# A change to a kernel

A Trainium2 kernel in raw Bass. Each change is traced through the code before it is run; then its result is given, and at the end why.

## The inputs

From the reference program:

~~~python
D_MODEL = 2048
BATCH = 1
SEQ = 256
DEPTH = 2
HEAD_DIM = 128
MIX_WIDTH = 2048
Q_BLOCK = 128
ROPE_THETA = 10000.0
EPS = 1e-6
MASKED = -1e30
FORCED = 1e9
NSA_HEADS = 8
NSA_KV_GROUPS = 2
NSA_CMP_LEN = 32
NSA_CMP_STRIDE = 16
NSA_CMP_HIDDEN = 256
NSA_SEL_LEN = 64
NSA_SEL_TOPN = 16
NSA_WINDOW = 512
DIFF_HEADS = 4
DIFF_QK_DIM = 64
DIFF_V_DIM = 128
DSA_HEADS = 12
DSA_KV_HEADS = 4
IDX_HEADS = 16
IDX_DIM = 64
DSA_TOPK_MAX = 256
MEM_HEADS = 4
MEM_LEN = 256
EVEN_SPLITS = (
    NSA_HEADS * HEAD_DIM,
    6 * NSA_KV_GROUPS * HEAD_DIM,
    NSA_HEADS * 3,
    NSA_HEADS * HEAD_DIM,
    DIFF_HEADS * 2 * DIFF_QK_DIM,
    DIFF_HEADS * 2 * DIFF_QK_DIM,
    DIFF_HEADS * DIFF_V_DIM,
    DIFF_HEADS * DIFF_V_DIM,
    MEM_HEADS * HEAD_DIM,
    MEM_HEADS * HEAD_DIM,
)
EVEN_IN = sum(EVEN_SPLITS)
ODD_IN = sum(ODD_SPLITS)
DEPTH_2 = 1
POOL_WIDTH = 1024
POOL_WINDOWS = (2, 4, 8, 16)
POOL_GROUPS = len(POOL_WINDOWS)
POOL_GROUP = POOL_WIDTH // POOL_GROUPS
def setup_inputs(seed=0):
    out = dict(first_inputs(seed))
    for name, value in second_inputs(seed + 1).items():
        if name != "x":
            out[name + "_2"] = value
    return out
def setup_inputs(seed=0):
    import zlib
    import numpy as np
    out = dict(_drawn_inputs(seed))
    spreads = {}
    factors = {'norm_gain': 3.049,
     'mem_norm_gain': 8.0,
     'mem_qk_gain': 8.0,
     'nsa_qk_gain': 8.0,
     'diff_qk_gain': 5.539,
     'diff_lambda': 7.103,
     'diff_subln_gain': 6.381,
     'dsa_qk_gain': 8.0,
     'g_mix_2': 4.806,
     'g_cross_2': 8.0,
     'g_mem_2': 8.0,
     'g_ffn_2': 64.0,
     'g_final_2': 7.839}
    for name, (base, spread) in spreads.items():
        noise = np.random.default_rng([zlib.crc32(name.encode()), seed]).standard_normal(out[name].shape)
        drawn = base * np.exp(spread * noise) if base else spread * noise
        out[name] = __import__('jax').numpy.asarray(drawn.astype(out[name].dtype))
    for name, factor in factors.items():
        out[name] = (out[name] * factor).astype(out[name].dtype)
    return out
~~~

## The kernel

This version passes the check below. Parts that the changes do not touch are left out, as marked.

~~~python
import math
from contextlib import ExitStack
import concourse.bass as bass
from concourse import mybir
import numpy as np
F32 = mybir.dt.float32
F32R = mybir.dt.float32r
BF16 = mybir.dt.bfloat16
I32 = mybir.dt.int32
U32 = mybir.dt.uint32
ALU = mybir.AluOpType
ACT = mybir.ActivationFunctionType
AX = mybir.AxisListType.X
P = 128
D = 2048
S = 256
NT = S // P
KC = D // P
DH = 128
# ... lines 20 to 22 left out
RAW = 4
COLS = 512
# ... lines 25 to 28 left out
OI, OZ, OM, ODD_IN = 2560, 3664, 5200, 6224
# ... lines 30 to 41 left out
    out["rope128"] = tiled(rot(t, 64, 10000.0))
# ... lines 43 to 75 left out
def build_in(nc, A, out, ctx):
    def sb(name, shape, dt=F32):
        return ctx.enter_context(nc.sbuf_tensor(name, shape, dt))
    def sem(name):
        return ctx.enter_context(nc.semaphore(name))
    ps = ctx.enter_context(nc.psum_tensor("ps", [P, 8, 512], F32))
# ... lines 82 to 84 left out
    hT_hi, hT_lo = hT[:, :, 0], hT[:, :, 1]
# ... lines 86 to 91 left out
    work = sb("work", [P, WORK])
# ... lines 93 to 97 left out
    small = sb("small", [P, 256])
    def W(off, *shape):
        n = int(np.prod(shape))
        assert off + n <= WORK, (off, shape)
        v = work[:, off:off + n]
        if len(shape) == 2:
            v = v.rearrange("p (a b) -> p a b", a=shape[0])
        elif len(shape) == 3:
            v = v.rearrange("p (a b c) -> p a b c", a=shape[0], b=shape[1])
        return v
# ... lines 108 to 111 left out
    evac_act = sem("evac_act")
    evac_dve = sem("evac_dve")
# ... lines 114 to 116 left out
    norm_r = sem("norm_r")
# ... lines 118 to 125 left out
    sq_ready = sem("sq_ready")
    sq_free = sem("sq_free")
# ... lines 128 to 153 left out
    x_in = sem("x_in")
    fin_in = sem("fin_in")
    fin_sum = sem("fin_sum")
    fin_var = sem("fin_var")
# ... lines 158 to 163 stand in the diff
    comp_mm = sem("comp_mm")
    comp_soft = sem("comp_soft")
    comp_exp = sem("comp_exp")
    comp_turned = sem("comp_turned")
# ... lines 168 to 185 left out
    class Gemm:
        def __init__(self, w, c0, c1, dst, step=COLS, order=(0, 1, 2, 3)):
            self.step, self.order = step, order
            self.first = len(items) // 4
            self.dst = dst
            self.widths = []
            self.act0, self.dve0 = evacs[-1]
            self.adds = dst is None
            for c in range(c0, c1, step):
# ... lines 195 to 197 left out
                for j in order if c == c0 else range(4):
                    at = 4 * KC // 4 * P * c + j * P * 4 * n
                    items.append(Item(w[at:at + P * 4 * n].rearrange("(p x) -> p x", p=P), (4, n)))
    class OutGemm:
        def __init__(self, w, parts, columns):
            self.first, self.parts = len(items) // 4, parts
            self.act0, self.dve0 = evacs[-1]
            self.steps = [[(j, c, j == part[0], j == part[-1]) for c in cols for j in part]
                          for part, cols in zip(parts, columns)]
            for j, c, _, _ in self.steps[0] + self.steps[1]:
                at = 4 * KC // 4 * P * COLS * c + j * P * 4 * COLS
                items.append(Item(w[at:at + P * 4 * COLS].rearrange("(p x) -> p x", p=P), (4, COLS)))
# ... lines 210 to 220 left out
    A_PROJ = W(11520, NT, 3608)
    AQT, AKT = W(4096, 8, S), W(6144, 4, S)
    RAWT, WINDOWS = W(10240, 4, S), Y[:, :, 0:1024]
    SCR = 18736
# ... lines 225 to 230 stand in the diff
        return A[f"{name}.{k}"]
    g_memkv = [None, None]
    g_m = [None, None]
    g_out = [None, None]
# ... lines 235 to 250 left out
    g_c = Gemm(part("odd_w", 0), 0, OI, C_PROJ)
# ... lines 252 to 255 left out
    g_out2 = OutGemm(part("w_out_2", 0), ((0, 1), (2, 3)), ((0, 1, 2, 3), (0, 1, 2, 3)))
    XKV = W(4096, NT, 1024)
    XQ = W(6144, NT, 512)
    MIXT, WPOOL, POOLM = W(12288, 8, S), W(14336, 8, S), W(16384, 8, S)
# ... lines 260 to 288 left out
    class Turn:
        def __init__(self, blocks, split=False, dve_only=False):
            self.first, self.blocks, self.split = len(turn_counts) - 1, blocks, split
            for b, (_, outs) in enumerate(blocks):
# ... lines 293 to 296 left out
                elif (self.first + b) % 2 == 0 and not dve_only:
# ... lines 298 to 300 left out
    def head_turn(srcs, dst, scale=None):
# ... lines 302 to 326 left out
    def heads_of(t, c0, n, dh=DH):
        return [t[:, :, c0 + h * dh:c0 + (h + 1) * dh] for h in range(n)]
    def plain_units(n_heads, qT, kT, vs, dst, mask=None, causal_keys=False, kind="plain", gate=None):
        us = []
        for t in range(NT):
            for h in range(0, n_heads, 2):
                us.append(dict(tile=t, nk=(t + 1) if causal_keys else NT, kind=kind,
# ... lines 334 to 336 left out
                               dst=dst(t, h), gate=None if gate is None else gate(t, h)))
# ... lines 338 to 480 left out
    def _(sp):
# ... lines 482 to 484 left out
        for n in range(n_static):
# ... lines 486 to 492 left out
            dst = raw[:, n % RAW, 0:it.size]
            sp.dma_start(dst, it.src).then_inc(landed[n % RAW], 16)
# ... lines 495 to 520 left out
    AT_RAW, AT_K, AT_K_ROOTS, AT_K_HEADS = 13, 17, 19, 20
    AT_B_SQUARES, AT_B_ROOTS, AT_B_HEADS, AT_B_TURN, AT_B, AT_BLK = 24, 26, 27, 31, 35, 36
    AT_CH, AT_SUB, AT_SUB_ROOTS, AT_SUB_HEADS, AT_KCN, AT_ROWS = 47, 48, 49, 50, 49, 52
    AT_CMP, AT_CMP_ROOTS, AT_CMP_HEADS, AT_KCT, AT_GATES, AT_QK = 51, 54, 55, 57, 58, 60
# ... lines 525 to 531 stand in the diff
            self.sq = 0
            self.pairs = 0
            self.hands = 0
        def done(self, ins):
# ... lines 536 to 538 left out
        def meet(self):
            self.arrive()
            self.wait_all()
# ... lines 542 to 546 left out
        def begin(self, g):
            self.slot, self.base = -1, g if isinstance(g, int) else 4 * g.first
        def until(self, slot):
            while self.slot < slot:
                yield
        def meet_at(self, slot):
            self.arrive()
            yield from self.until(slot)
            self.wait_all()
        def pair_at(self, slot):
            self.pairs += 1
            self.eng.drain().then_inc(both, 1)
            yield from self.until(slot)
            self.eng.wait_ge(both, 2 * self.pairs)
# ... lines 561 to 569 left out
        def side(self, program, n):
            if program is not None:
                self.slot = n - self.base
                next(program, None)
        def rest(self, program):
            self.slot = 10 ** 6
# ... lines 576 to 578 left out
    def _(pe):
        st = Steps(pe, None)
        turns = {}
        def turn_pair(name):
# ... lines 583 to 597 left out
            if name in ("x1", "x2"):
                pe.wait_ge(evac_dve, g_out[name == "x2"].dve0 + 4 + pair + 1)
            if name == "x3":
                pe.wait_ge(evac_dve, g_out2.dve0 + 8)
            next(steps)
            turns[name][1] += 1
        def gemm(g, side=None, turned=None, turning=None):
            n_full = sum(w == g.step for w in g.widths)
            def group(i, q, width, turned=None, turning=None, order=(0, 1, 2, 3)):
                par = (g.first + q) % 2
                for j in range(4):
# ... lines 609 to 612 left out
                    for k in range(4):
                        c = 4 * order[j] + k
                        for t in range(NT):
                            o = ps[:, 2 * par + t, 0:width]
                            hi, lo = hT_hi[:, c, t * P:(t + 1) * P], hT_lo[:, c, t * P:(t + 1) * P]
# ... lines 618 to 627 left out
                    if side is not None:
                        st.side(side, 4 * (g.first + i) + j)
            def emptied(i):
                if not isinstance(i, int) or g.dve0 + i - 1 > 0:
                    if not g.adds:
                        pe.wait_ge(evac_act, i + (g.act0 - 1))
                    pe.wait_ge(evac_dve, i + (g.dve0 - 1))
            pairs = n_full // 2 if n_full >= 4 and side is None and not turned and not turning else 0
            if pairs:
                first = 0
                if g.dve0 < 3:
# ... lines 639 to 650 left out
        def out_part(g, p, rows=None, ahead=0, turning=None, side=None):
# ... lines 652 to 655 left out
            for m, (j, c, begins, ends) in enumerate(steps):
                n = first + m
                if begins:
                    pe.wait_ge(evac_act, g.act0 - (n_sum == 0))
# ... lines 660 to 665 stand in the diff
                        o = ps[:, 2 * ((g.first + n_sum) % 2) + t, :]
                        hi, lo = hT_hi[:, 4 * j + k, t * P:(t + 1) * P], hT_lo[:, 4 * j + k, t * P:(t + 1) * P]
                        wh, wl = w_hi[:, n % 2, k * COLS:(k + 1) * COLS], w_lo[:, n % 2, k * COLS:(k + 1) * COLS]
                        pe.matmul(o, hi, wh, start=begins and k == 0, stop=False)
# ... lines 670 to 696 left out
        def scores(n):
# ... lines 698 to 701 left out
            for i in range(2):
                o = ps[:, u["bank"], i * w:(i + 1) * w]
                if u["mask"] is not None:
# ... lines 705 to 764 left out
        def cross_side():
            yield
            pe.wait_ge(evac_act, g_xk.act0 + 1)
            pe.wait_ge(evac_dve, g_xk.dve0 + 1)
# ... lines 769 to 781 left out
        def cmp_gemm(side):
            for j in range(2):
                pe.wait_ge(evac_act, cmp_act0 - 1 + j)
                pe.wait_ge(evac_dve, cmp_dve0 - 1 + j)
# ... lines 786 to 800 left out
        def first_side():
            yield from memory_side(0)
            yield from st.until(AT_RAW)
            pe.wait_ge(evac_act, g_akv.act0 + 1)
            pe.wait_ge(evac_dve, g_akv.dve0 + 1)
# ... lines 806 to 816 left out
            pe.wait_ge(evac_act, cmp_act0 + 2)
# ... lines 818 to 880 left out
        def index_side():
            yield from memory_side(1)
            yield from st.until(AT_TURN + 1)
# ... lines 884 to 887 left out
            yield from st.until(AT_SCORES)
# ... lines 889 to 918 left out
        pe.wait_ge(evac_dve, g_out[0].dve0 + 4)
# ... lines 920 to 926 left out
        gemm(g_c, side)
# ... lines 928 to 938 left out
        st.begin(g_in2)
        gemm(g_in2, side, turned="x2")
        st.rest(side)
        st.meet()
# ... lines 943 to 952 stand in the diff
        st.rest(side)
        st.meet()
        out_part(g_out2, 1, rows="y2", ahead=2, turning=("mem2", (3, 5, 6)))
        gemm(g_xk, turned="mem2")
# ... lines 957 to 968 left out
        for j in range(4):
            n = 4 * co_first + j
            pe.wait_ge(lo_done, n + 1)
            for t in range(NT):
                o = ps[:, 2 * (j % 2) + t, :]
                if j >= 2 and t == 0:
                    pe.wait_ge(evac_dve, co_dve0 + j - 1)
                for k in range(4):
                    hi, lo = hT_hi[:, k, t * P:(t + 1) * P], hT_lo[:, k, t * P:(t + 1) * P]
# ... lines 978 to 986 left out
        pe.wait_ge(evac_dve, co_dve0 + 4)
        scaled_pair(0)
        scaled_pair(1)
        def key_scores(g):
            if g == 0:
                turned(plan["sk"])
            pe.wait_ge(evac_act, pq_act0 + g + 1)
            pe.wait_ge(evac_dve, pq_dve0 + g + 1)
# ... lines 995 to 1003 left out
        for g in range(4):
            if g >= 2:
                pe.wait_ge(evac_act, pq_act0 + g - 1)
                pe.wait_ge(evac_dve, pq_dve0 + g - 1)
            for j in range(4):
# ... lines 1009 to 1012 left out
                for k in range(4):
                    for c in range(4):
# ... lines 1015 to 1019 left out
                        pe.matmul(o, w_hi[:, n % 2, a:a + P], hT_hi[:, kc], start=first, stop=False,
# ... lines 1021 to 1142 left out
    SS, RR, NEG, RSUM, RINV, LAMC, M8 = 0, 64, 132, 140, 148, 156, 168
# ... lines 1144 to 1146 left out
    def hv(ap, h):
        return ap.rearrange("p (h d) -> p h d", h=h)
    def head_jobs(t, c0, n, dh, g, scale=1.0, rope=True, step=None):
# ... lines 1150 to 1152 left out
    SCALE = DH ** -0.5
# ... lines 1154 to 1159 left out
    ROPE_A = W(24240, NT, 256)
    J_c = head_jobs(C_PROJ, 0, 12, DH, 0, SCALE, step=6) + head_jobs(C_PROJ, 1536, 4, DH, 1)
    ROPE = ROPE_A
    ROPE64 = W(23440, NT, 128)
    ROPE_IN = W(14496, NT, 256)
    ROPE64_IN = W(21632, NT, 128)
    @block.scalar
    def _(act):
        st = Steps(act, act_step)
# ... lines 1169 to 1171 left out
        def load(dst, src):
            act.dma_start(dst, src).then_inc(late_in, 16)
            late[0] += 16
        def loaded():
            act.wait_ge(late_in, late[0])
        def split(q, s, size):
# ... lines 1178 to 1180 left out
            act.activation(w_hi[:, s % 2, 0:size], raw[:, s, 0:size], ACT.Copy).then_inc(hi_done, 1)
# ... lines 1182 to 1198 left out
        def gemm(g, side=None, turned=None, turning=None, rows=None):
            def evac(i):
# ... lines 1201 to 1204 left out
                dst = g.dst[1 + i][:, 0, 0:w] if isinstance(g.dst, tuple) else g.dst[:, 0, i * g.step:i * g.step + w]
                act.wait_ge(norm_r, norms[0])
                act.activation(dst, ps[:, 2 * par, 0:w], ACT.Copy, scale=sm(NR)).then_inc(evac_act, 1)
# ... lines 1208 to 1221 left out
        def out_part(g, p, rows=None, fore=0, turning=None, side=None):
# ... lines 1223 to 1235 left out
        def norm_part(rows, slot, short):
            for t in range(NT):
                if slot == (0 if short else 1 + t):
                    act.activation(Y[:, t], rows[:, t], ACT.Square, accum_out=sm(NSUM + t)).then_inc(norm_sum, 1)
                    norms[0] += t
            if slot == (2 if short else 4):
# ... lines 1242 to 1246 left out
        def turn_steps(T):
            for b, (srcs, outs) in enumerate(T.blocks):
                n = T.first + b
                if T.split:
                    act.wait_ge(turn_ready, n + 1)
                    for hi, lo, (c0, c1), gain in outs:
                        act.activation(hi, ps[:, 4 + n % 4, c0:c1], ACT.Copy,
                                       scale=1.0 if gain is None else gain).then_inc(turn_act, 1)
                elif n % 2 == 0:
                    act.wait_ge(turn_ready, n + 1)
                    for dst, (r0, r1), (c0, c1), scale in outs:
                        src = ps[r0:r1, 4 + n % 4, c0:c1]
                        if len(dst.shape) == 3:
                            src = src.rearrange("p (a b) -> p a b", a=dst.shape[1])
                        act.activation(dst, src, ACT.Copy, scale=scale or 1.0).then_inc(turn_act, 1)
# ... lines 1262 to 1266 left out
        def attend_steps(T):
            N = len(T.units)
            lag = 2 if T.aside and T.rework else 1
            for r in range(N + lag):
# ... lines 1271 to 1281 left out
                if r >= lag:
# ... lines 1283 to 1285 left out
                    act.wait_ge(t_ready, n + 1)
                    if n >= 2:
                        act.wait_ge(o_ready, n - 1)
                    pt = 6 if T.aside else 6 + n % 2
# ... lines 1290 to 1301 stand in the diff
                sqs[0] += 1
                if j % 2 == 1:
                    yield
        def qk(jobs, tables=(), mid=None, end=None):
            for _ in squares(jobs):
# ... lines 1307 to 1309 left out
            for dst, src in tables:
                load(dst, src)
            tot = sum(j[1] for j in jobs)
            act.activation(sm(SS, tot), sm(SS, tot), ACT.Sqrt)
            if mid:
                mid()
# ... lines 1316 to 1322 left out
        def gain_rows(pairs):
            for slot, ap in pairs:
                load(gsm[:, slot, 0:ap.shape[-1]], ap.partition_broadcast(P))
        def keys_side():
            act.wait_ge(evac_dve, g_memkv[1].dve0 + 2)
            yield from squares(J_mk)
            yield from st.until(AT_MK_ROOTS - 1)
            yield from st.pair_at(AT_MK_ROOTS)
            tot = sum(j[1] for j in J_mk)
            act.activation(sm(SS, tot), sm(SS, tot), ACT.Sqrt)
            yield from st.pair_at(AT_MK_HEADS)
            yield from st.pair_at(AT_MK_TURN)
# ... lines 1335 to 1340 left out
        def memory_side(l):
            loaded()
            act.wait_ge(evac_dve, g_m[l].dve0 + 2)
            yield from squares(J_mq)
            yield from st.pair_at(AT_MEM_ROOTS)
            tot = sum(j[1] for j in J_mq)
            act.activation(sm(SS, tot), sm(SS, tot), ACT.Sqrt)
            if l == 0:
# ... lines 1349 to 1351 left out
                load(LAM.rearrange("p a b -> p (a b)"),
                     A["diff_lambda"][0].rearrange("a b -> (a b)").partition_broadcast(P))
                load(ROPE64, A["rope64"])
                load(ROPE_A, A["rope128"])
                load(PET, A["pe_t"])
                load(W2, A["cmp_w2"])
                load(ROPE_C, A["rope_cmp"])
                load(VIS, A["cmp_vis"])
            yield from st.pair_at(AT_MEM_HEADS)
            silu(M_PROJ[:, :, 512:1024])
            loaded()
            yield from st.pair_at(AT_MEM_TURN)
# ... lines 1364 to 1369 left out
        def block(m):
            if m >= 2:
                act.wait_ge(item_used, 4 * cmp_first + m - 1)
            act.activation(c_hi[:, m % 2], WINDOWS[:, m // 4, m % 4 * S:(m % 4 + 1) * S], ACT.Copy).then_inc(blk_hi, 1)
        def first_side():
# ... lines 1375 to 1381 left out
            act.wait_ge(evac_dve, g_akv.dve0 + 3)
# ... lines 1383 to 1389 left out
            act.wait_ge(evac_dve, g_b.dve0 + 2)
# ... lines 1391 to 1429 left out
            yield from st.pair_at(AT_CMP)
            yield from squares(J_cmp_aq)
            yield from st.until(AT_CMP_ROOTS - 1)
            yield from st.pair_at(AT_CMP_ROOTS)
            tot = sum(j[1] for j in J_cmp_aq)
            act.activation(sm(SS, tot), sm(SS, tot), ACT.Sqrt)
# ... lines 1436 to 1439 left out
            yield from st.pair_at(AT_CMP_HEADS)
# ... lines 1441 to 1443 left out
            act.wait_ge(evac_dve, g_gz.dve0 + 3)
# ... lines 1445 to 1449 left out
        def compressed(r):
# ... lines 1451 to 1453 left out
            if r == 6:
                act.wait_ge(comp_mm, 2)
                act.activation(PCT, ps[:, 3, 0:2 * P].rearrange("p (t k) -> p t k", t=NT), ACT.Copy
# ... lines 1457 to 1464 left out
        def pool_side():
# ... lines 1466 to 1473 left out
            for b in range(2):
                act.activation(MIXT[:, 2 * b:2 * b + 2], ps[:, 4 + b, :].rearrange("p (a t) -> p a t", a=2), ACT.Copy)
            load(COUNT, A["dil_count"])
            load(W(16896, NT, S), A["dil_mask"])
# ... lines 1478 to 1482 left out
        def index_side():
            yield from memory_side(1)
            yield from st.until(AT_ROPE - 1)
            loaded()
            yield from st.pair_at(AT_ROPE)
            yield from st.until(AT_TURN - 1)
            yield from st.pair_at(AT_TURN)
            yield from st.until(AT_TURN + 1)
            yield from turn_steps(plan["iq"])
            yield from turn_steps(plan["ik"])
            yield from st.until(AT_SCORES)
            for v in range(16):
                act.wait_ge(rel_ready, v + 1)
# ... lines 1496 to 1507 stand in the diff
            tot = sum(j[1] for j in J_c)
            act.activation(sm(SS, tot), sm(SS, tot), ACT.Sqrt)
            yield from st.pair_at(AT_HEADS)
            yield from st.until(AT_C_SILU)
            act.wait_ge(evac_dve, g_cz.dve0 + 3)
# ... lines 1513 to 1515 left out
        load(ident[:], A["ident"])
        load(gains[:], A["gains"])
# ... lines 1518 to 1522 left out
        act.activation(sm(144), sm(145), ACT.Copy)
# ... lines 1524 to 1539 left out
        def hidden(j):
            act.wait_ge(item_used, 4 * cmp_first + 4 * j + 4)
            act.activation(CH[0:32, j], ps[0:32, 2 * ((cmp_first + j) % 2), 0:CMP_HID], ACT.Silu).then_inc(evac_act, 1)
# ... lines 1543 to 1556 left out
        load(MK[1], mk_kept)
        load(MV[1], mv_kept)
        gain_rows([(3, A["mem_qk_gain"][1, 0]), (0, A["dsa_qk_gain"][0, 0]), (1, A["dsa_qk_gain"][0, 1])])
        load(ROPE64_IN, A["rope64"])
# ... lines 1561 to 1565 left out
        gemm(g_c, side)
# ... lines 1567 to 1575 left out
        load(WPOOL.rearrange("p (g c) e -> p g c e", g=4), A["w_pool_2"][0].rearrange("g (c p) e -> p g c e", p=P))
        load(POOLM, A["pool"].rearrange("p s g t -> p (s g) t"))
        load(sm(176, 8), A["pool_scale_2"])
        act.dma_start(posi[:], A["positions_2"]).then_inc(late_in, 16)
        late[0] += 16
        load(inv2[:], A["inv2"])
        out_part(g_out[1], 1, rows="y1b", fore=2, turning=("x2", (5, 9, 10)))
        side = pool_side()
        st.begin(g_in2)
# ... lines 1585 to 1595 stand in the diff
        st.rest(side)
        st.meet()
        out_part(g_out2, 1, rows="y2", fore=2, turning=("mem2", (3, 5, 6)))
        gemm(g_xk, turned="mem2", rows=Y)
# ... lines 1600 to 1611 left out
        load(IOTA, A["iota"])
        for j in range(2):
            load(SKN[:, j], A["sub_keys"][j])
        def squared(j):
            act.wait_ge(evac_dve, co_dve0 + j + 1)
# ... lines 1617 to 1629 left out
        def scale_rows(q):
            act.activation(Y[:, 0, q * 512:(q + 1) * 512], x[:, 0, q * 512:(q + 1) * 512], ACT.Copy, scale=sm(NR)
# ... lines 1632 to 1638 left out
        def pq_evac(g):
            act.wait_ge(item_used, 4 * (pq_first + g) + 4)
            act.activation(PQT[:, 4 * g:4 * g + 2], ps[:, 2 * (g % 2), :].rearrange("p (a t) -> p a t", a=2),
                           ACT.Copy).then_inc(evac_act, 1)
        def take_scores(g):
            act.wait_ge(key_ready, 2 * g + 1)
            act.activation(SC[:, 0, 4 * g:4 * g + 4], ps[:, 4 + 2 * g % 4, :].rearrange("p (a t) -> p a t", a=4),
                           ACT.Copy).then_inc(key_act, 1)
# ... lines 1647 to 1680 left out
        def high(i, s, q):
            if not isinstance(i, int) or 4 * i + s >= 2 or q > HALVED and s == 1:
                act.wait_ge(item_used, 4 * i + (v_first[q] + s - 1))
            act.activation(c_hi[:, s % 2], CTS[q % 2][:, bass.ds(4 * i + s, 1)].rearrange("p a t -> p (a t)"),
                           ACT.Copy).then_inc(c_hi_done, 1)
# ... lines 1686 to 1696 left out
        def half_high(i, s, k, j):
# ... lines 1698 to 1701 left out
            act.activation(c_hi[:, j], CTS[HALVED % 2][:, bass.ds(8 * i + (2 * s + j), 1)].rearrange("p a t -> p (a t)"),
                           ACT.Copy).then_inc(c_hi_done, 1)
# ... lines 1704 to 1753 left out
        for t in range(NT):
            act.wait_ge(fin_r, t + 1)
            act.wait_ge(fin_mul, 2 * t + 2)
            act.activation(x[:, t, 0:1024], XG[:, t], ACT.Copy, scale=sm(136 + t)).then_inc(act_out, 1)
# ... lines 1758 to 1769 left out
    def _(dve):
        st = Steps(dve, dve_step)
# ... lines 1772 to 1775 left out
        def split(q, s, size):
            dve.wait_ge(hi_done, 4 * q + (s + 1))
            dve.tensor_tensor(w_lo[:, s % 2, 0:size], raw[:, s, 0:size], w_hi[:, s % 2, 0:size].bitcast(F32),
                              ALU.subtract).then_inc(lo_done, 1)
# ... lines 1780 to 1796 left out
        def gemm(g, side=None, turned=None, turning=None, normed=False):
            def evac(i):
# ... lines 1799 to 1804 left out
                else:
                    dst = g.dst[1 + i][:, 1, 0:w] if isinstance(g.dst, tuple) else g.dst[:, 1, i * g.step:i * g.step + w]
                    e = dve.tensor_scalar(dst, ps[:, 2 * par + 1, 0:w], sm(NR + 1), None, ALU.mult)
                e.then_inc(evac_dve, 1)
# ... lines 1809 to 1822 left out
        def out_part(g, p, rows=None, fore=0, turning=None, side=None):
            first, sum0, steps = g.part(p)
            n_sum = sum0
            def evac(m):
# ... lines 1827 to 1830 left out
                e.then_inc(evac_dve, 1)
# ... lines 1832 to 1857 left out
        def turn_steps(T):
            for b, (srcs, outs) in enumerate(T.blocks):
                n = T.first + b
                if T.split:
                    for m, (hi, lo, (c0, c1), gain) in enumerate(outs):
                        dve.wait_ge(turn_act, turn_counts[n + 1][0])
                        src = ps[:, 4 + n % 4, c0:c1]
                        if gain is None:
                            dve.tensor_tensor(lo, src, hi.bitcast(F32), ALU.subtract).then_inc(turn_dve, 1)
                        else:
                            dve.scalar_tensor_tensor(out=lo, in0=src, scalar=gain, in1=hi.bitcast(F32),
                                                     op0=ALU.mult, op1=ALU.subtract).then_inc(turn_dve, 1)
                elif n % 2 == 1:
                    dve.wait_ge(turn_ready, n + 1)
                    for dst, (r0, r1), (c0, c1), scale in outs:
# ... lines 1873 to 1875 left out
                        if scale:
                            dve.tensor_scalar(dst, src, scale, None, ALU.mult).then_inc(turn_dve, 1)
                        else:
                            dve.tensor_copy(dst, src).then_inc(turn_dve, 1)
# ... lines 1880 to 1884 left out
        def attend_steps(T):
            N = len(T.units)
            lag = 2 if T.aside and not T.rework else 3
            for r in range(N + lag):
                if r < N:
# ... lines 1890 to 1892 left out
                    dve.tensor_reduce(sm(NEG + 2 * (n % 4), 2), hv(ps[:, units[n]["bank"], 0:2 * w], 2), AX, ALU.max,
                                      negate=True).then_inc(m_ready, 1)
                if 1 <= r <= N:
# ... lines 1896 to 1899 left out
                    if u["kind"] == "dilated":
# ... lines 1901 to 1903 left out
                        dve.tensor_reduce(sm(RSUM + c, 2), pb, AX, ALU.add).then_inc(a_ready, 1)
# ... lines 1905 to 1918 left out
                if r >= lag:
# ... lines 1920 to 1924 left out
                    o = hv(ps[:, 7 if T.aside else n % 2, 0:nv * P], nv)
                    if u["kind"] == "gated" and not u["sets"]:
                        for i in range(2):
                            y = u["dst"][:, i * P:(i + 1) * P]
                            e = dve.scalar_tensor_tensor(out=y, in0=o[:, i], scalar=sm(RINV + c + i), in1=y,
                                                         op0=ALU.mult, op1=ALU.add)
                    elif u["kind"] == "diff":
                        e = dve.tensor_copy(u["dst"], o[:, 0])
                    else:
                        e = dve.tensor_tensor(hv(u["dst"], 2), o,
# ... lines 1935 to 1941 left out
        def rotate_steps(src, dst, n, dh, C, Sn, r=None, rows=P):
            half = dh // 2
            if r is not None:
                na = hv(W(TA, n * dh)[0:rows], n)
                done(dve.tensor_tensor(na, src, r.unsqueeze(2).broadcast_to([rows, n, dh]), ALU.mult))
            else:
                na = src
            nb = hv(W(TB_, n * dh)[0:rows], n)
            nc_ = hv(W(TA, n * dh)[0:rows], n) if r is None else dst
            def b(ap, w):
                return ap.unsqueeze(1).broadcast_to([rows, n, w])
            dve.tensor_tensor(nb[:, :, 0:half], na[:, :, half:dh], b(Sn[:, 0:half], half), ALU.mult)
            dve.tensor_tensor(nb[:, :, half:dh], na[:, :, 0:half], b(Sn[:, half:dh], half), ALU.mult)
            if n * dh > 512:
                yield
            done(dve.tensor_tensor(nc_, na, b(C, dh), ALU.mult))
            done(dve.tensor_tensor(dst, nc_, nb, ALU.add))
# ... lines 1959 to 1972 stand in the diff
                if len(offs) % 2 == 0:
                    yield
            dve.wait_ge(sq_free, sqs[0])
            for (src, n, dh, *_), o in zip(jobs, offs):
                rows = src.shape[0]
                v = small[0:rows, SS + o:SS + o + n]
                dve.tensor_scalar(v, v, 1.0 / dh, EPS, ALU.mult, ALU.add)
            if at:
                yield from st.until(at[0] - 1)
                yield from st.pair_at(at[0])
                if mid:
                    mid()
                yield from st.pair_at(at[1])
            else:
                st.meet()
                if mid:
                    mid()
                st.meet()
            done(dve.reciprocal(sm(RR + off0, off - off0), sm(SS + off0, off - off0)))
            table_of = None
            for k, ((src, n, dh, g, scale, rope, where), o) in enumerate(zip(jobs, offs)):
                rows = src.shape[0]
                r = small[0:rows, RR + o:RR + o + n]
                src = src if len(src.shape) == 3 else hv(src, n)
                if rope:
                    if table_of != (g, where == "cmp"):
                        table_of = (g, where == "cmp")
                        tab = W(TAB, NT, 2 * dh)
                        gb = gsm[:, g, 0:dh]
                        base = rope_table if dh == DH else ROPE64
                        if where == "cmp":
                            tab, base = W(TAB, 1, 2 * dh), ROPE_C.unsqueeze(1)
                        tiles, half = tab.shape[1], dh // 2
                        def bb(ap):
                            return ap.unsqueeze(1).broadcast_to([P, tiles, ap.shape[-1]])
                        dve.tensor_tensor(tab[:, :, 0:dh], base[:, :, 0:dh], bb(gb), ALU.mult)
                        dve.tensor_tensor(tab[:, :, dh:dh + half], base[:, :, dh:dh + half], bb(gb[:, half:dh]),
                                          ALU.mult)
                        done(dve.tensor_tensor(tab[:, :, dh + half:2 * dh], base[:, :, dh + half:2 * dh],
# ... lines 2012 to 2015 left out
                    yield from rotate_steps(src, src, n, dh, tab[0:rows, i, 0:dh], tab[0:rows, i, dh:2 * dh], r, rows)
                    yield
                else:
                    na = hv(W(TA, n * dh)[0:rows], n)
                    done(dve.scalar_tensor_tensor(out=na, in0=src, scalar=scale,
                                                  in1=r.unsqueeze(2).broadcast_to([rows, n, dh]),
                                                  op0=ALU.mult, op1=ALU.mult))
                    done(dve.tensor_tensor(src, na, gsm[:, g, 0:dh].unsqueeze(1).broadcast_to([rows, n, dh]),
                                           ALU.mult))
                    if jobs is J_sub and k == len(J_sub) - 1:
                        gate_by(Y[:, :, 1024:1536], B_PROJ[:, :, 1536:2048])
            if not at:
# ... lines 2028 to 2030 left out
        def keys_side():
            yield from qk_steps(J_mk, None, None, at=(AT_MK_ROOTS, AT_MK_HEADS))
            yield from st.until(AT_MK_TURN - 1)
            yield from st.pair_at(AT_MK_TURN)
# ... lines 2035 to 2066 left out
        def block(m):
            dve.wait_ge(blk_hi, m + 1)
            dve.tensor_tensor(c_lo[:, m % 2], WINDOWS[:, m // 4, m % 4 * S:(m % 4 + 1) * S], c_hi[:, m % 2].bitcast(F32),
                              ALU.subtract).then_inc(blk_lo, 1)
        def first_side():
# ... lines 2072 to 2115 left out
            heads = qk_steps(J_sub, None, None, at=(AT_SUB_ROOTS, AT_SUB_HEADS))
# ... lines 2117 to 2131 left out
            heads = qk_steps(J_cmp_aq, None, ROPE_A, at=(AT_CMP_ROOTS, AT_CMP_HEADS))
# ... lines 2133 to 2203 left out
        def pool_side():
# ... lines 2205 to 2234 left out
            for b in range(2, 4):
                dve.tensor_copy(MIXT[:, 2 * b:2 * b + 2], ps[:, 4 + b, :].rearrange("p (a t) -> p a t", a=2))
# ... lines 2237 to 2243 left out
        def index_side():
            yield from memory_side(1)
            yield from st.until(AT_ROPE - 1)
            yield from st.pair_at(AT_ROPE)
            for t in range(NT):
                for h in range(2):
                    v = hv(C_PROJ[:, t, 2560 + 512 * h:3072 + 512 * h], 8)
# ... lines 2251 to 2259 left out
            yield from st.until(AT_TURN - 1)
            yield from st.pair_at(AT_TURN)
            st.hand()
            yield from st.until(AT_TURN + 1)
            yield from turn_steps(plan["iq"])
            yield from turn_steps(plan["ik"])
            yield from st.until(AT_SCORES)
            accs = [W(SCR + 1024 + 256 * t, S) for t in range(NT)]
            for v in range(16):
                t, b = v // 8, v % 8
                dve.wait_ge(relu_done, v + 1)
                for i in range(2):
                    e = dve.scalar_tensor_tensor(
                        out=accs[t], in0=W(SCR + 512 * (v % 2) + S * i, S),
                        scalar=C_PROJ[:, t, 3648 + 2 * b + i:3649 + 2 * b + i],
                        in1=causal[:, t] if b + i == 0 else accs[t], op0=ALU.mult, op1=ALU.add)
                    if i == 0:
# ... lines 2277 to 2283 stand in the diff
            for r in range(8):
                for t in range(NT):
                    e = dve.max(best[t], a[t])
                done(e)
                for t in range(NT):
# ... lines 2289 to 2302 stand in the diff
        turn_pair("mem0")
        split(0, 0, 2048)
        turn_pair("mem0")
        deferred.append(-1)
# ... lines 2307 to 2337 left out
        gemm(g_c, side)
# ... lines 2339 to 2347 left out
        st.meet()
        out_part(g_out[1], 1, rows="y1b", fore=2, turning=("x2", (5, 9, 10)))
        side = pool_side()
        st.begin(g_in2)
# ... lines 2352 to 2364 stand in the diff
        st.rest(side)
        st.meet()
        out_part(g_out2, 1, rows="y2", fore=2, turning=("mem2", (3, 5, 6)))
        gemm(g_xk, turned="mem2", normed=True)
# ... lines 2369 to 2380 left out
        for j in range(4):
# ... lines 2382 to 2386 left out
            e.then_inc(evac_dve, 1)
        norms[0] += 1
        dve.wait_ge(quarter_sq, 8)
        done(dve.tensor_reduce(sm(NSUM, 2), sm(SQUARES, 8).rearrange("p (t q) -> p t q", t=NT), AX, ALU.add))
# ... lines 2391 to 2403 left out
        def pq_evac(g):
            dve.wait_ge(item_used, 4 * (pq_first + g) + 4)
            dve.tensor_copy(PQT[:, 4 * g + 2:4 * g + 4], ps[:, 2 * (g % 2) + 1, :].rearrange("p (a t) -> p a t", a=2)
                            ).then_inc(evac_dve, 1)
        def top16(jobs):
            for vals, idx, data, other in jobs:
                e = dve.max(vals[:, 0:8], data)
            done(e)
            for vals, idx, data, other in jobs:
                dve.max_index(idx[:, 0:8], vals[:, 0:8], data)
            for vals, idx, data, other in jobs:
                e = dve.match_replace(other, vals[:, 0:8], data, TAKEN)
            done(e)
            yield 2.0 * jobs[0][2].shape[-1] / P - jobs[0][2].shape[-1] // 256 * 1.2
            for vals, idx, data, other in jobs:
                e = dve.max(vals[:, 8:16], other)
            done(e)
            for vals, idx, data, other in jobs:
                e = dve.max_index(idx[:, 8:16], vals[:, 8:16], other)
            done(e)
            yield 1.3 * jobs[0][2].shape[-1] / P - jobs[0][2].shape[-1] // 256 * 0.8
# ... lines 2425 to 2524 left out
        def add_halves(i, s, q):
            dve.wait_ge(item_used, 4 * i + (u_first[q] + s + 1))
            dve.tensor_reduce(CTS[q % 2][:, bass.ds(4 * i + s, 1)].rearrange("p a t -> p (a t)"),
                              ps[:, s % 2, :].rearrange("p (n t) -> p t n", n=2), AX, ALU.add).then_inc(sums_done, 1)
# ... lines 2529 to 2555 left out
        def half_low(i, s, k, j):
            dve.wait_ge(c_hi_done, 8 * i + (c_first[HALVED] + 32 * k + 2 * s + j + 1))
            dve.tensor_tensor(c_lo[:, j], CTS[HALVED % 2][:, bass.ds(8 * i + (2 * s + j), 1)].rearrange("p a t -> p (a t)"),
                              c_hi[:, j].bitcast(F32), ALU.subtract).then_inc(c_lo_done, 1)
# ... lines 2560 to 2579 left out
        for q in range(PARTS):
            def low_c(i, s):
                dve.wait_ge(c_hi_done, 4 * i + (c_first[q] + s + 1))
                dve.tensor_tensor(c_lo[:, s % 2], CTS[q % 2][:, bass.ds(4 * i + s, 1)].rearrange("p a t -> p (a t)"),
                                  c_hi[:, s % 2].bitcast(F32), ALU.subtract).then_inc(c_lo_done, 1)
# ... lines 2585 to 2655 left out
    rows = [a.pop("mem_norm_gain")[None], a.pop("norm_gain")] + [
        a.pop(k) for k in ("g_mix_2", "g_mem_2", "g_cross_2", "g_ffn_2")]
# ... lines 2658 to 2665 left out
        rows, width = w.shape
# ... lines 2667 to 2698 left out
~~~

## The check

Each version is built for the chip and then run in the instruction-level simulator with its race detector on. The run must end, and the outputs must be finite and agree with the reference within bounds. A version can fail by a data race, a semaphore race, a deadlock, NaN or inf, wrong values, a read of memory that it has not written, or a refusal by the build. The simulator fills memory that was never written with NaN and refuses most reads of bytes that still belong to an earlier tile.

## Change 1, to the kernel above

~~~diff
--- before.py
+++ after.py
@@ -158,6 +158,8 @@
     fin_sd = sem("fin_sd")
     dve_out = sem("dve_out")
     mix_hi = sem("mix_hi")
+    mix_ready = sem("mix_ready")
+    mix_lo = sem("mix_lo")
     gelu_done = sem("gelu_done")
     sums_done = sem("sums_done")
     cmp_ready = sem("cmp_ready")
@@ -225,6 +227,7 @@
     SQ, TA, TB_ = SCR, SCR + 768, SCR + 1536
     TAB = SCR + 2304
     C_PROJ = W(4096, NT, 5200)
+    SQ_C = 4096 + 3664
     CQT = W(14496, 12, S)
     IQT, IKZ = W(14496, 8, S), W(16544, 2, S)
     def part(name, k):
@@ -525,7 +528,7 @@
     AT_DQ_TURN, AT_DILATED = 1, 5
     AT_C_SILU = 44
     AT_ANGLES, AT_POOL, AT_POOLED, AT_DQ, AT_DK = 6, 10, 14, 18, 26
-    AT_ROPE, AT_TURN, AT_SCORES, AT_SQUARES, AT_ROOTS, AT_HEADS = 13, 17, 21, 33, 36, 37
+    AT_ROPE, AT_TURN, AT_SCORES, AT_SQUARES, AT_C_KEYS, AT_ROOTS, AT_HEADS = 13, 17, 21, 26, 30, 36, 37
     class Steps:
         def __init__(self, eng, s):
             self.eng, self.s, self.n, self.phase = eng, s, 0, 0
@@ -660,6 +663,8 @@
                     pe.wait_ge(evac_dve, g.dve0 + n_sum - 1)
                 if rows:
                     pe.wait_ge(turn_dve, turn_counts[plan[rows].first + 2 * g.parts[p].index(j) + 2][1])
+                if g is g_out2 and p == 0:
+                    pe.wait_ge(mix_lo, 4 * j + 4)
                 pe.wait_ge(lo_done, n + 1)
                 for k in range(4):
                     for t in range(NT):
@@ -943,10 +948,9 @@
         for g in range(4):
             for e in range(2):
                 for c in range(2):
-                    pe.matmul(ps[:, g, e * S:(e + 1) * S], WPOOL[:, 2 * g + c, e * P:(e + 1) * P], MIXT[:, 2 * g + c],
-                              start=(c == 0), stop=(c == 1))
-        st.meet()
-        st.meet()
+                    mm = pe.matmul(ps[:, 4 + g, e * S:(e + 1) * S], WPOOL[:, 2 * g + c, e * P:(e + 1) * P],
+                                   MIXT[:, 2 * g + c], start=(c == 0), stop=(c == 1))
+            mm.then_inc(mix_ready, 1)
         side = dilated_side()
         st.begin(g_out2)
         out_part(g_out2, 0, side=side)
@@ -1290,12 +1294,12 @@
                     act.activation(PTB[:, n % 2, 0:m], ps[:, pt, 0:m * P].rearrange("p (m q) -> p m q", m=m),
                                    ACT.Copy).then_inc(pt_ready, 1)
                 yield
-        def squares(jobs):
+        def squares(jobs, sq=SQ):
             for j, (src, n, dh, *_, where) in enumerate(jobs):
                 if sqs[0]:
                     act.wait_ge(sq_free, sqs[0])
                 rows = src.shape[0]
-                dst = W(SQ, n * dh)[0:rows]
+                dst = W(sq, n * dh)[0:rows]
                 if len(src.shape) == 3:
                     dst = hv(dst, n)
                 act.activation(dst, src, ACT.Square).then_inc(sq_ready, 1)
@@ -1496,12 +1500,20 @@
                 if v >= 2:
                     act.wait_ge(rel_used, v - 1)
                 act.activation(W(SCR + 512 * (v % 2), 512), ps[:, 4 + v % 2, :], ACT.Relu).then_inc(relu_done, 1)
-                if v % 2 == 1:
+                if v % 2 == 1 and st.slot == AT_SQUARES - 1:
+                    yield from st.pair_at(AT_SQUARES)
+                    act.wait_ge(evac_act, g_c.act0 + 3)
+                    act.wait_ge(evac_dve, g_c.dve0 + 3)
+                    sums = squares(J_c, SQ_C)
+                elif v % 2 == 1:
+                    if st.slot in (AT_SQUARES, AT_SQUARES + 1):
+                        next(sums)
                     yield
-            yield from st.until(AT_SQUARES - 1)
-            yield from st.pair_at(AT_SQUARES)
+            yield from st.until(AT_C_KEYS)
             load(ROPE_IN, A["rope128"])
-            yield from squares(J_c)
+            act.wait_ge(evac_act, g_c.act0 + 4)
+            act.wait_ge(evac_dve, g_c.dve0 + 4)
+            yield from sums
             loaded()
             yield from st.until(AT_ROOTS - 1)
             yield from st.pair_at(AT_ROOTS)
@@ -1585,11 +1597,10 @@
         gemm(g_in2, side, turned="x2", rows=x)
         st.rest(side)
         st.meet()
-        st.meet()
         for c in range(8):
-            act.activation(hT_hi[:, c], ps[:, c // 2, (c % 2) * S:(c % 2 + 1) * S], ACT.Copy,
+            act.wait_ge(mix_ready, c // 2 + 1)
+            act.activation(hT_hi[:, c], ps[:, 4 + c // 2, (c % 2) * S:(c % 2 + 1) * S], ACT.Copy,
                            scale=sm(176 + c)).then_inc(mix_hi, 1)
-        st.meet()
         side = dilated_side()
         st.begin(g_out2)
         out_part(g_out2, 0, side=side)
@@ -1959,14 +1970,14 @@
         def qk(jobs, mid=None):
             for _ in qk_steps(jobs, mid, ROPE):
                 pass
-        def qk_steps(jobs, mid, rope_table, at=None, off0=0):
+        def qk_steps(jobs, mid, rope_table, at=None, off0=0, sq=SQ):
             off = off0
             offs = []
             for src, n, dh, g, scale, rope, where in jobs:
                 sqs[0] += 1
                 dve.wait_ge(sq_ready, sqs[0])
                 rows = src.shape[0]
-                dve.tensor_reduce(small[0:rows, SS + off:SS + off + n], hv(W(SQ, n * dh)[0:rows], n), AX,
+                dve.tensor_reduce(small[0:rows, SS + off:SS + off + n], hv(W(sq, n * dh)[0:rows], n), AX,
                                   ALU.add).then_inc(sq_free, 1)
                 offs.append(off)
                 off += n
@@ -2277,7 +2288,12 @@
                         done(e)
                 e.then_inc(rel_used, 1)
                 dve.wait_ge(rel_used, v + 1)
-                if v % 2 == 1:
+                if v % 2 == 1 and st.slot == AT_SQUARES - 1:
+                    yield from st.pair_at(AT_SQUARES)
+                    heads = qk_steps(J_c, None, ROPE_IN, at=(AT_ROOTS, AT_HEADS), sq=SQ_C)
+                elif v % 2 == 1:
+                    if st.slot in (AT_SQUARES, AT_SQUARES + 1):
+                        next(heads)
                     yield
             a, o = accs, [W(SCR + 1536, S), W(SCR, S)]
             best = [sm(M8, 8), sm(M8 + 8, 8)]
@@ -2289,14 +2305,14 @@
                     e = dve.match_replace(o[t], best[t], a[t], TAKEN)
                 done(e)
                 a, o = o, a
-                if r % 2 == 1:
+                if st.slot == AT_C_KEYS:
+                    next(heads)
+                if r < 7:
                     yield
             for t in range(NT):
                 done(dve.tensor_scalar(a[t], a[t], TAKEN / 2, MASKED, ALU.is_gt, ALU.mult))
                 done(dve.tensor_tensor(mask2[:, t], a[t], causal[:, t], ALU.min))
-            yield from st.until(AT_SQUARES - 1)
-            yield from st.pair_at(AT_SQUARES)
-            yield from qk_steps(J_c, None, ROPE_IN, at=(AT_ROOTS, AT_HEADS))
+            yield from heads
         dve.memset(small[:], 0.0)
         st.meet()
         turn_pair("mem0")
@@ -2352,13 +2368,11 @@
         gemm(g_in2, side, turned="x2", normed=True)
         st.rest(side)
         st.meet()
-        st.meet()
         for c in range(8):
             dve.wait_ge(mix_hi, c - c % 2 + 2)
-            dve.scalar_tensor_tensor(out=hT_lo[:, c], in0=ps[:, c // 2, (c % 2) * S:(c % 2 + 1) * S],
+            dve.scalar_tensor_tensor(out=hT_lo[:, c], in0=ps[:, 4 + c // 2, (c % 2) * S:(c % 2 + 1) * S],
                                      scalar=sm(176 + c), in1=hT_hi[:, c].bitcast(F32), op0=ALU.mult,
-                                     op1=ALU.subtract)
-        st.meet()
+                                     op1=ALU.subtract).then_inc(mix_lo, 1)
         side = dilated_side()
         st.begin(g_out2)
         out_part(g_out2, 0, side=side)
~~~

### Trace

1. The hunks in order.
 - Two new semaphores, `mix_ready` and `mix_lo`.
 - `SQ_C = 4096 + 3664`, an offset in `work`.
 - `AT_SQUARES` goes from 33 to 26; `AT_C_KEYS = 30` is new.
 - PE `out_part`: for `g_out2` part 0, a wait on `mix_lo`.
 - PE pool matmuls move from banks 0-3 to banks 4-7, with an increment per bank; two meets go.
 - ACT `squares` gets a buffer argument; ACT `index_side` interleaves J_c squares with the relus.
 - ACT mix: `mix_ready` waits, banks 4-7, two meets out.
 - DVE `qk_steps` gets `sq`; DVE `index_side` interleaves the reduces with scores and top-k.
 - DVE mix: banks 4-7, `mix_lo`, two meets out.

2. Meet counts. Before, PE ran meet, matmuls, meet, meet; ACT and DVE ran meet, meet, copies, meet. Now each runs one. The three counts stay equal, so no later meet is shifted.

3. Do the pool matmuls find banks 4-7 free? `pool_side` empties them into MIXT (`ps[:, 4 + b]`, b 0-1 on ACT, 2-3 on DVE). `st.rest(side)` and `st.meet()` follow on all engines before PE writes. Closed, and MIXT and WPOOL readiness rests on the same meet.

4. Mix chain. `mm.then_inc(mix_ready, 1)` sits in the g loop, on the last matmul of bank 4+g. The Trainium skill says matmuls complete in program order and that the increment belongs on the producer, so the count g+1 means bank 4+g is whole. ACT at c=0 waits 1, c=3 waits 2, c=7 waits 4. DVE waits `c - c % 2 + 2`: c=0 waits 2, c=3 waits 4, c=7 waits 8. DVE reads bank 4+c//2 only after both ACT reads of it, while ACT has moved to the next bank and PE to one beyond. No two engines share a bank. The PSUM reads by ACT and DVE are all fp32-sized, which is legal.

5. Can `out_part` read hT too early? Part 0 holds j = 0, 1. For j=0, hT chunks 0-3 need `mix_lo` 4; for j=1, chunks 4-7 need 8. `mix_lo` of c implies `mix_hi` of c, since DVE waited for it. The second item is (j=1, c=0), so from item 1 on all mix reads are complete. The accumulators go to `2 * ((g.first + n_sum) % 2) + t`, banks 0-3, which the pool no longer uses; the g_in2 evacuations are covered by `evac_act` and `evac_dve`. Old hT readers finished before the meet.

6. Does `dilated_side` on PE write banks 4-7 while DVE still reads banks 6 and 7? At slot 0 only `mix_lo` 4 is assured. Its first named slot is `AT_DQ_TURN = 1`; by item 1 `mix_lo` is 8. The body is left out, so nothing more can be shown. ACT and DVE enter their own `dilated_side` after `mix_ready` 4 and `mix_hi` 8 respectively, so WPOOL and MIXT are already read.

7. Where is SQ_C? C_PROJ tile 0 is 4096-9295; 7760 is column 3664, which is OZ. A J_c job is at most 6*128 = 768 wide, so columns 3664-4431 of tile 0. The index weights end at 3648+2*7+1 = 3663. There is no overlap with live index columns. The next writer is the ACT evacuation of g_cz.

8. Slots. `AT_C_SILU = 44` follows g_cz, which is 3 groups; g_c is 5 groups; the index part is 1104 columns, also 3 groups. That fits index 0-11, g_c 12-31, g_cz 32-43, with `AT_ROPE = 13`. Group 2 of g_c ends at slot 23 and group 3 at slot 27. At slot 26 ACT waits `g_c.act0 + 3`; at slot 30, `+ 4`. ACT's own evacuations lag by about two slots, so the self-wait is satisfiable.

9. The loop by hand on both engines. Slot 21: v=0,1. Slot 25: v=8,9, then `pair_at(26)` increments and yields. Slot 26: the pair wait, `sums` / `heads` created, v=10,11, `next`: jobs 0,1. Slot 27: v=12,13, jobs 2,3. Slot 28: v=14,15. J_c appears to have four 6-head jobs and two 4-head jobs. ACT at slot 30 squares jobs 4,5; DVE has r=0 at slot 29 and r=1 at slot 30, where `next(heads)` reduces jobs 4,5. The pairings agree, and `sq_ready`/`sq_free` alternate in the same order on both sides. The first four jobs read columns 0-1535 (groups 0-2), the last two columns 1536-2047 (group 3): the waits match.

10. Round r=7 falls at slot 36, after which DVE reaches `pair_at(AT_ROOTS)`. ACT arrived at 35 and blocks at 36 for the second increment. Does DVE need ACT beyond slot 36 to get there? Its split of item 36 needs `hi_done`; if ACT issues that split before its side call, it is available. The loop bodies are left out; PE calls its side last in an item, and nothing printed makes a cycle. The DVE `until(35)` falls through, so no slot is lost. Pair numbers stay equal: 26, 36, 37.

11. Is the z write over SQ_C ordered after the last reduce? ACT never waits on the last `sq_free` before evacuating g_cz group 0. The reduces are at DVE slot 30; later DVE splits raise `lo_done`, PE waits `lo_done` for items 32-35, and the ACT evacuation follows those matmuls. The Trainium skill calls the VectorE queue strict FIFO; each split's increment follows the earlier reduces, so the chain orders them.

12. Other overlaps. ROPE_IN at 14496 covers IQT; its load at slot 30 follows ACT's wait `rel_ready` 16, after PE read IQT. The old SQ (SCR to SCR+767) would have hit the relu buffers and `o[1]`; SQ_C avoids that. `heads` uses TA, TB_ and TAB only after the masks, since it stops at reduces until then. SS columns 0-31 and M8 at 168 are apart. Group 3's evacuation reaches the rotations through the pair at 36.

13. Weighing: the riskiest access is SQ_C under the later z evacuation, closed by the `lo_done`-to-matmul chain; next is bank reuse by `dilated_side`, closed from item 1 by `mix_lo` 8. The hidden slot order leaves some doubt. The forecast is that the version passes.

Verdict before the run: it passes the check (chance of passing: 77 in 100).

### Result

The version passed the check. It also gave the right result on a Trainium2 chip.

## Why change 1 passed

A near version failed with a data race:

~~~text
RaceCondition: Single-core race (core 0)
READ(work) without proper synchronization with prior op WRITE(work) which is Activation instruction #458, but this READ is only synchronized with Activation instructions through #457.
Prior Instruction I-13645 : ACT Activation wait:S[norm_r]>=3 out=[dt.float32@work_set+5632:[[24928, 128], [1, 512]]] in=[dt.float32@ps_set:[[4096, 128], [1, 512]], 0, dt.float32@small_set+190:[[256, 128], [1, 1]], 0] func=ActivationFunctionType.Copy  update:S[evac_act]++1
[cut]
~~~

From that version to this one (the hunks that bear on the fault; 6 others are left out):

~~~diff
--- before.py
+++ after.py
@@ -1508,4 +1511,6 @@
                     yield
             yield from st.until(AT_C_KEYS)
+            load(ROPE_IN, A["rope128"])
+            act.wait_ge(evac_act, g_c.act0 + 4)
             act.wait_ge(evac_dve, g_c.dve0 + 4)
             yield from sums
~~~

The tight place is the last two squares of `J_c`. They run on ACT, and the tile 0 one reads columns that ACT itself has just evacuated.

The near version's prior write is at `work_set+5632`. C_PROJ starts at 4096, and 5632 − 4096 = 1536, so this is tile 0 of group 3 of `g_c` (512 columns). The reader is not named. It is likely the tile 0 key square, since the second `head_jobs` of `J_c` starts at column 1536.

The near version waited only for `evac_dve, g_c.dve0 + 4`. That counts tile 1, evacuated by DVE, and does not cover ACT's own tile 0 write of group 3. The message accordingly has the read ordered through Activation #457, one short of #458.

This version adds `act.wait_ge(evac_act, g_c.act0 + 4)` before `yield from sums`. The named write carries `update:S[evac_act]++1`, so the fourth increment from `act0` is that write completing.

The message and the added wait together give the deciding rule: program order on ACT does not count as synchronization. The Trainium skill's VectorE page agrees for close cases. It calls same-engine read-after-write unsafe without a semaphore on DVE, and reports a stale ScalarE accumulator output read as the next op's `scale`. What the near version would do on a chip is not run.

The trace in hindsight. The forecast was right. Step 9 decided it: columns 0-1535 need groups 0-2, columns 1536-2047 need group 3, and "the waits match". Recounted, both hold: 1536 / 512 = 3 groups, then the fourth.

Step 8 tested the `evac_act` waits only for whether they can be met, not for what they prevent. Step 13 ranked `SQ_C` riskiest, while the near run broke at the group 3 read.

Step 6 rested on the left-out `dilated_side` body, step 9 on the left-out body of `head_jobs` ("appears to have"), step 10 on left-out loop bodies. The pass settles, for the simulator, the bank reuse, the slot-36 pair and the safety of `SQ_C` that step 11 argued, though not which chain orders it; the chip result is a separate, correct run.

To carry over. When a reader is moved earlier on the engine that also wrote the data, check for a wait or an explicit drain that covers that engine's own writes up to the exact group read; a wait on the other engine's semaphore covers them only if that engine had first waited, directly or through a chain of waits on other engines, for them or for later work of this engine.
